# A change to a kernel

A Trainium2 kernel in Tile. Each change is traced through the code before it is run; then its result is given, and at the end why.

## The inputs

From the reference program:

~~~python
D_MODEL = 1024
BATCH = 1
SEQ = 512
DEPTH = 1
DEC_BATCH = 8
DEC_SEQ = 1
PAST_LEN = 1024
PAGE_SIZE = 128
N_HEADS = 8
HEAD_DIM = 64
KV_HEADS = 2
GQA_GROUP = N_HEADS // KV_HEADS
D_ATTN = N_HEADS * HEAD_DIM
D_CONV = D_MODEL - D_ATTN
D_KV = KV_HEADS * HEAD_DIM
CMP_BLOCK = 32
CMP_STRIDE = 16
CMP_RATIO = CMP_BLOCK // CMP_STRIDE
CMP_HIDDEN = HEAD_DIM
SLC_BLOCK = 64
SLC_TOPN = 16
N_LOCAL_BLOCKS = 2
WINDOW = 512
FORCED_SCORE = 1e4
CONV_WIDTH = 31
N_EXPERT_GROUPS = 4
EXPERTS_PER_GROUP = 8
N_EXPERTS = N_EXPERT_GROUPS * EXPERTS_PER_GROUP
D_EXPERT = 256
MOE_TOPK = 2
Q_BLOCK = 128
EPS = 1e-6
NEG_INF = -1e30
D_IN = D_ATTN + 6 * D_KV + 3 * N_HEADS + 2 * D_CONV
kernel_name = 'hymba_nsa_conformer_hmoe_step'
~~~

## The kernel

This version passes the check below. Parts that the changes do not touch are left out, as marked.

~~~python
from contextlib import ExitStack
import ml_dtypes
import numpy as np
import concourse.bass as bass
import concourse.tile as tile
from concourse import mybir
F32 = mybir.dt.float32
BF16 = mybir.dt.bfloat16
F32R = mybir.dt.float32r
I32 = mybir.dt.int32
AF = mybir.ActivationFunctionType
ALU = mybir.AluOpType
AX = mybir.AxisListType
PSUM = bass.MemoryType.PSUM
DRAM = bass.MemoryType.DRAM
NEG = -1e30
EPS = 1e-6
SEQ, D, NB, DH, NE, DE = 512, 1024, 8, 64, 32, 256
NT = SEQ + NB
CAP = 64
NF = 6
CN = 2
# ... lines 23 to 31 stand in the diff
EN, EV = 9, 1.25
NX = (7, 9, 9, 10)
AS = (4, 7, 7, 8, 8, 12, 12, 15)
WOC, WOI, FI = 2, 3, (0, 0, 0, 0)
QUEUE = "wsC sq C wsA gw new r0 r1 r2 r3"
FILL = (3, 0, 4, 5, 7, 1, 2, 2, 0, 19, 12, 1, 1, 3, 2, 1, 0, 0, 9, 2, 2, 0, 3, 2, 2, 1, 1, 4, 2, 0, 6, 3, 0, 0, 0, 1, 5, 2, 1, 0, 3, 3, 2, 1, 2, 1, 10)
PRE = (7, 2, 5)
HV = 4
OV0 = NE + HV
MAXX = 16
NBLK = OV0 + MAXX
BIG = 8192.0
# ... lines 44 to 47 left out
def _consts():
    p = np.arange(128)
# ... lines 50 to 55 left out
    n, j = p % 64, np.arange(17)
# ... lines 57 to 61 left out
    c["mnew"] = np.where(b[:, None] == np.arange(8), 0, NEG)
    c["eg"] = (p[:, None] % 32 == b[None, :])
    c["hm"] = ((p % 8)[:, None] == np.arange(8))
    c["io14"] = np.broadcast_to(np.arange(1, 15), (128, 14))
    c["cm"] = np.where(p[None, :] > p[:, None], NEG, 0)
    q = np.arange(4)[None, :, None] * 128 + p[:, None, None]
    nn = np.arange(32)[None, None, :]
    c["cmask"] = np.where((nn * 16 + 31 <= q) & (nn < 31), 0, NEG).reshape(128, 128)
# ... lines 70 to 72 left out
    for k, v in c.items():
        if v is None:
            early = n
            continue
        v = np.asarray(v, np.float32).reshape(128, -1)
# ... lines 78 to 81 left out
def _route():
    p = np.arange(128)
    e32 = np.arange(32)[None, :]
    su, al = np.zeros((128, 34)), np.zeros((128, 34))
    su[:, :32], su[:, 32], al[:, :32] = p[:, None] < e32, 1, 1
    full = lambda v: np.broadcast_to(v, (128, len(v)))
    h = {"trl": p[:, None] < p[None, :], "su": su, "al": al, "slot": full(np.arange(128) % 64), "blk": full(np.arange(NBLK)),
         "eio": full(np.arange(32)), "rev": full(64 - np.arange(32)), "thr": full(64 * np.arange(1, 9))}
    f = {"dmask": (p < NE - NF)[:, None], "half": (p // 64)[:, None] + 4 * BIG, "valid": (p < NB)[:, None],
         "inv": np.where(p < NB, 0, -1000)[:, None], "ti": full(128 * (np.arange(10) // 2) - BIG)}
    off, cols, n = {}, [], 0
    for k, v in list(h.items()) + list(f.items()):
        w = v.shape[1]
        if k in h:
            w //= 2
            v = np.ascontiguousarray(v.astype(np.float32).astype(ml_dtypes.bfloat16)).view(np.float32)
        off[k] = (n, w, k in h)
        cols.append(v.astype(np.float32))
# ... lines 100 to 103 left out
def layout(x):
# ... lines 105 to 108 left out
    p = np.arange(128)
    first = (2 * (p % 8)[:, None] + np.arange(2)).astype(np.int32)
    a["PTI"] = f(np.concatenate([np.stack([pt[2 * r + p // 64, (p // 8) % 8] for r in range(4)], 1), first], 1))
    def quarters(rows, m=32):
        v = np.zeros((4, 32, 8, 32), np.float32)
        v[:, :rows.shape[0]] = rows.reshape(-1, 8, 4, 32).transpose(2, 0, 1, 3)
        return v.reshape(128, 256)
    def rep(row):
        return quarters(np.broadcast_to(row.reshape(1, 1024), (32, 1024)))
    cc = np.concatenate([x["c_sample"], x["c_prompt"]], 0)
    ba = x["b_ada"].reshape(6, 1024)
    a["PKA"] = f(np.concatenate([quarters(cc), rep(x["norm1_g"])] + [rep(ba[i]) for i in range(6)], 1))
    wd = x["w_dw"][0].reshape(31, 4, 128).transpose(2, 0, 1).reshape(128, 124)
    col = lambda v: v.reshape(4, 128).T
    gat = x["g_attn_out"].reshape(2, 4, 64).transpose(0, 2, 1).reshape(128, 4)
    vec = np.concatenate([wd] + [col(x[k]) for k in ("b_dw", "conv_ln_g", "conv_ln_b", "g_conv_out")] + [gat], 1)
    a["PKE"] = f(np.concatenate([x["pos_cmp"][0].reshape(2, 16, 128).transpose(2, 0, 1).reshape(128, 32),
                                 x["w_cmp2"].reshape(128, 64)], 1))
    chunk = lambda v: v.reshape(8, 128, -1).transpose(1, 0, 2)
# ... lines 128 to 130 left out
    a["PKB"] = f(np.concatenate([quarters(x["x_sample"].reshape(8, 1024)), rep(x["norm2_g"]), vec], 1))
    a["PKR"] = f(np.concatenate([chunk(wr).reshape(128, 288), br], 1))
    a["GF"] = f(np.broadcast_to(x["final_g"], (128, 1024)))
    a["GFQ"] = rep(x["final_g"])
    a["SC"] = f(x["state_conv"].reshape(8, 30, 4, 128).transpose(3, 2, 0, 1).reshape(128, 960))
    a["WC1"] = f(x["w_cmp1"][0].reshape(2, 16, 128, 64).transpose(2, 0, 1, 3).reshape(128, 2048))
    a["WA"] = f(x["w_ada"][0].reshape(8, 128, 3, 2, 8, 4, 32).transpose(2, 0, 1, 5, 3, 4, 6).reshape(24, 128, 2048))
    wq = wi[:, :512].reshape(1024, 2, 4, 64).transpose(0, 2, 1, 3).reshape(1024, 512)
# ... lines 139 to 142 left out
    a["WI"] = f(np.stack([chunk(w).reshape(128, 2048) for w in pages]))
    pages = [np.concatenate([wi[:, 512 + 256 * j:768 + 256 * j], wi[:, 1280 + j:1304:3]], 1) for j in range(3)]
    a["WKV"] = f(np.stack([chunk(w).reshape(128, 2112) for w in pages]))
    wo = x["w_out"][0]
    woa = wo[:512].reshape(2, 4, 64, 2, 512).transpose(3, 0, 2, 1, 4).reshape(2, 128, 2048)
    woc = wo[512:].reshape(4, 128, 2, 512).transpose(2, 1, 0, 3).reshape(2, 128, 2048)
    a["WO"] = f(np.stack([woa[0], woc[0], woa[1], woc[1]]))
    for nm, k in (("WG", "w_gate"), ("WU", "w_up")):
        a[nm] = f(x[k][0].reshape(NE, 8, 128, 256).transpose(0, 2, 1, 3).reshape(NE * 128, 2048))
    a["WD"] = f(x["w_down"][0].reshape(NE, 2, 128, 1024).transpose(0, 2, 1, 3).reshape(NE * 128, 2048))
    a["X"] = f(x["x_prompt"].reshape(4, 128, 1024))
    a["CMP"] = f(x["cache_cmp_kv"].reshape(-1, 2048))
    a["SLC"] = f(x["cache_slc_kv"].reshape(-1, 2048))
    a["WIN"] = f(x["state_win_kv"].reshape(4, 128, 2048))
# ... lines 157 to 162 stand in the diff
    es = ExitStack()
    def pool(name, bufs=1, **kw):
        return es.enter_context(tc.tile_pool(name=name, bufs=bufs, **kw))
    V, S, G, PE, SP = nc.vector, nc.scalar, nc.gpsimd, nc.tensor, nc.sync
    cp = pool("cp")
    pg = pool("pg", NPAGE)
    e2 = pool("e2", 2)
    ps = pool("ps", 2, space=PSUM)
    dr = pool("dr", space=DRAM)
    def page(name, w=2048):
        t = pg.tile([128, PW], F32, tag="E", name=name)
        return t[:, :w]
    def small(name, n=256):
        return e2.tile([128, 264], F32, tag="a1", bufs=6, name=name)[:, :n]
    def mid(name, n=512):
        return e2.tile([128, 512], F32, tag="b2", bufs=4, name=name)[:, :n]
    def acc(name, shape=(128, 512)):
        return ps.tile(list(shape), F32, tag="A", bufs=4, name=name)
    def tps(name, shape=(128, 512)):
        return ps.tile(list(shape), F32, tag="T", bufs=2, name=name)
    def lng(name, shape=(128, 512)):
        return ps.tile(list(shape), F32, tag="O", bufs=2, name=name)
    turn = [0]
    mark = {}
    def evac(out, in_, scale=None, eng=None):
        if eng is None:
            eng = "VS"[turn[0] % 2]
            turn[0] += 1
        if eng == "S":
            mark["S"] = S.activation(out, in_, AF.Copy, scale=1.0 if scale is None else scale)
        elif scale is None:
            mark["V"] = V.tensor_copy(out, in_)
        else:
            mark["V"] = V.tensor_scalar(out, in_, scale, None, op0=ALU.mult)
    def carve(t):
        at = [0]
        def take(n):
            at[0] += n
            return t[:, at[0] - n:at[0]]
        return take
    pti = cp.tile([128, 6], I32, name="pti")
    SP.dma_start(pti, I["PTI"])
    nca, nkb = _CONST.shape[1] - _EARLY, I["PKB"].shape[1]
    CA = page("CA", nca + nkb)
    pkb = CA[:, nca:]
    CI = cp.tile([128, _EARLY], F32, name="CI")
    S.dma_start(CI, I["consts"][:, :_EARLY])
    pke = cp.tile([128, 96], F32, name="pke")
    S.dma_start(pke, I["PKE"])
    posT = pke[:, 0:32].rearrange("p (c a) -> p c a", c=2)
    w2 = pke[:, 32:96]
    wc1 = page("wc1").rearrange("p (c a f) -> p c a f", c=2, a=16)
    for h in range(2):
        for c in range(2):
            SP.dma_start(wc1[:, c].rearrange("p (r h s) f -> p h r s f", r=2, h=2)[:, h],
                         I["WC1"].rearrange("p (c r h s f) -> p c h r s f", c=2, r=2, h=2, s=4)[:, c, h])
# ... lines 219 to 227 left out
    V.scalar_tensor_tensor(cidx, pti[:, 0:4].unsqueeze(2).to_broadcast([128, 4, 2]), 16.0,
                           pti[:, 4:6].unsqueeze(1).to_broadcast([128, 4, 2]), op0=ALU.mult, op1=ALU.add)
    raw = {}
    def load_raw(kind, pr, hs=(0, 1)):
        for h in hs:
            t = page(f"{kind}{pr}{h}")
            g = G.indirect_dma_start(out=t, out_offset=None, in_=I[kind],
# ... lines 235 to 237 left out
    pka = page("pka")
    pkr = cp.tile([128, 324], F32, name="pkr")
    xpg, wa0, wiraw = [None, None], [], {}
    def early(what, k):
        if what == "C":
            load_raw("CMP", k // 2, (k % 2,))
        elif what == "A":
            wa0.append(page(f"wada0_{k}"))
            G.dma_start(wa0[k], I["WA"][k])
        elif what == "X":
            if k % 2 == 0:
                xpg[k // 2] = page(f"x{k // 2}")
            G.dma_start(xpg[k // 2][:, 1024 * (k % 2):1024 * (k % 2) + 1024], I["X"][k])
        elif what == "I":
            nm, src, n = INS[k]
            wiraw[nm] = page(nm, 8 * n)
            G.dma_start(wiraw[nm], src())
        elif what == "P":
            G.dma_start(pka[:, 0:256], I["PKA"][:, 0:256])
        elif what == "Q":
            G.dma_start(pka[:, 256:], I["PKA"][:, 256:])
        elif what == "B":
            G.dma_start(pkb, I["PKB"])
        else:
            mark["G"] = G.dma_start(CA[:, :nca], I["consts"][:, _EARLY:])
            with tc.issue_after(mark["G"].ins):
                G.dma_start(pkr, I["PKR"])
    INS = [("wkv0", lambda: I["WKV"][0], 264)] + [(f"wi{k}", lambda k=k: I["WI"][k], 256) for k in (1, 0, 3, 2)]
    count, todo = {}, list(EARLY)
    def ahead_to(n):
        while todo and len(EARLY) - len(todo) < n:
            what = todo.pop(0)
# ... lines 270 to 273 left out
    take = carve(pkb)
    xs4, g2q, vec = take(256), take(256), take(144)
# ... lines 276 to 278 left out
    take = carve(pka)
    c4, g1q, bada = take(256), take(256), take(1536)
    m4 = bada.rearrange("p (i f) -> p i f", i=6)
    mh = cp.tile([128, 8], F32, name="mh")
    G.memset(mh, -0.5)
    one = cp.tile([128, 1], F32, name="one")
    G.memset(one, 1.0)
    def rsq(out, in_, scale, eps, n, m=128):
        t = e2.tile([128, 8], F32, name="rsqt", tag="rsqt", bufs=4)
        V.tensor_scalar(t[:m, :n], in_, scale, eps, op0=ALU.mult, op1=ALU.add)
        G.tensor_tensor(out, t[:m, :n], mh[:m, :n], op=ALU.pow)
# ... lines 290 to 292 left out
    def load_ada(r, c):
        t = page(f"wada{r}_{c}")
        mark["SP"] = SP.dma_start(t, I["WA"][8 * r + c])
# ... lines 296 to 352 left out
        S.activation(th4, c4, AF.Tanh, scale=0.5)
        cs4 = small("cs4")
        V.scalar_tensor_tensor(cs4, th4, 1.0, c4, op0=ALU.add, op1=ALU.mult)
# ... lines 356 to 359 left out
    def norm_x(i):
        with tc.issue_after(mark["S"].ins):
            xt = xpg[i // 2][:, 1024 * (i % 2):1024 * (i % 2) + 1024]
# ... lines 363 to 398 left out
    for j in range(len(units) + 2):
# ... lines 400 to 405 left out
        if j == 1:
            pb = tps("pb", (128, 1))
# ... lines 408 to 442 left out
        V.tensor_tensor(lo, full, hi, op=ALU.subtract)
    def input_tile(i):
        for hh in range(2):
            p = tps("xT")
# ... lines 447 to 450 left out
            for j in range(4):
                c = 4 * hh + j
                o, s_ = full[:, 128 * j:128 * j + 128], p[:, 128 * j:128 * j + 128]
# ... lines 454 to 458 left out
    def quarter_rstd(out, x, scale, eps):
        jk = small("jks")
        st = e2.tile([128, 2], F32, name="st", tag="st")
        S.activation(jk, x, AF.Square, accum_out=st[:, 0:1])
        p = tps("qs", (128, 1))
        PE.matmul(p, sel, st[:, 0:1], start=True, stop=True)
        rsq(out, p, scale, eps, 1)
# ... lines 466 to 472 left out
        V.tensor_scalar(wdwh, wdw, 0.5, None, op0=ALU.mult)
# ... lines 474 to 497 left out
    def conv(blk):
# ... lines 499 to 502 left out
        for k in range(29, -1, -1):
            s_ = 30 - k
# ... lines 505 to 519 left out
        V.tensor_tensor(sT_, sT_, wk.unsqueeze(2).to_broadcast([128, 4, 8, 30]), op=ALU.mult)
        V.tensor_reduce(ys, sT_, axis=AX.X, op=ALU.add)
# ... lines 522 to 542 left out
        PE.matmul(p, sq, one, start=True, stop=True)
        rsq(ra[:, j, i:i + 1], p, 1.0 / 512, EPS if j == 0 else 4 * EPS, 1)
    on = c4(128)
# ... lines 546 to 666 left out
    V.tensor_scalar(gate, gate, 0.5, 0.5, op0=ALU.mult, op1=ALU.add)
# ... lines 668 to 713 left out
    for pr in range(4):
# ... lines 715 to 730 left out
    def softmax(P, gcol):
        st = e2.tile([128, 4], F32, name="sst", tag="sst", bufs=4)
        V.tensor_reduce(st[:, 0:1], P, axis=AX.X, op=ALU.max, negate=True)
        S.activation(P, P, AF.Exp, bias=st[:, 0:1], accum_out=st[:, 1:2])
# ... lines 735 to 741 left out
        for pr in range(4):
# ... lines 743 to 745 left out
        V.tensor_scalar(Pc, Pc, rc_, None, op0=ALU.mult)
# ... lines 747 to 772 left out
        V.tensor_reduce(gs, ghm, axis=AX.X, op=ALU.add)
        V.tensor_scalar(gs, gs, 0.5, 0.5, op0=ALU.mult, op1=ALU.add)
    def scores_new():
        psn = acc("psn", (128, 64))
        for pr in range(4):
# ... lines 778 to 786 left out
        for pr in range(4):
# ... lines 788 to 801 left out
        V.tensor_tensor(bw, pbw, b36, op=ALU.add)
    def compressed_prompt():
        V.memset(kcbd, 0.0)
        pk = acc("pkp", (128, 32))
# ... lines 806 to 809 left out
        pvv = acc("pvp", (32, 128))
# ... lines 811 to 813 left out
    def keys_turned(br):
        p = tps("kTp")
# ... lines 816 to 821 left out
    def scores(kind, n, mask, noff):
        P = page("Ps", 2056) if kind == "SLC" else Pwin
        todo = []
        def close():
            sb, pr, kT, pS = todo.pop(0)
            PE.matmul(pS[32 * pr:32 * pr + 32, :], qb[:, pr, :], kT, start=True, stop=True)
            if pr == 3:
                V.tensor_tensor(P[:, 512 * sb:512 * sb + 512].rearrange("p (s c) -> p s c", s=4), pS.rearrange("p (s c) -> p s c", s=4),
                                mask.unsqueeze(1).to_broadcast([128, 4, 128]), op=ALU.add)
        for sb in range(n // 4):
            pS = acc("pS")
            for pr in range(4):
                pT = tps("pT")
                for j in range(4):
                    PE.transpose(pT[:, 128 * j:128 * j + 128], row(kind, pr, 4 * sb + j)[:, 0].rearrange("p k d -> p (k d)"), ident)
                kT = mid("kT")
                evac(kT, pT, None, kte.pop(0))
                todo.append((sb, pr, kT, pS))
                if len(todo) > 2:
                    close()
                steps()
        while todo:
# ... lines 844 to 852 left out
    def mix(kind, P, n):
        for sb in range(n // 4):
            pT = tps("pT")
# ... lines 856 to 858 left out
            PT = mid("PT").rearrange("p (a b) -> p a b", a=4)
# ... lines 860 to 868 left out
    plan = [p.split() for p in PLAN.split(",")]
    assert sorted(sum(plan, [])) == sorted(T)
    def steps():
        for nm in plan.pop(0) if plan else ():
            T[nm]()
# ... lines 874 to 887 left out
    pnT = tps("pnT", (128, 128))
    PE.transpose(pnT, Pn, ident)
    PnT = mid("PnT", 128)
    evac(PnT, pnT)
    for pr in range(4):
        PE.matmul(po[32 * pr:32 * pr + 32, :], PnT[:, 32 * pr:32 * pr + 32], kvs[:, 128:256], start=False, stop=True)
    nw = O[8][0].rearrange("b (n s) c k d -> b n s (c k d)", s=8)
    for pr in range(4):
        t = raw["WIN", pr].rearrange("p s c k d -> p s (c k d)")
        SP.dma_start(nw[2 * pr:2 * pr + 2, :, 0:7].rearrange("b n s f -> (b n) s f"), t[:, 1:8])
        for b in range(2):
            SP.dma_start(nw[2 * pr + b, 0:63, 7], t[64 * b + 1:64 * b + 64, 0])
    osb = mid("osb", 128)
    evac(osb, po)
    poT = tps("poT", (128, 128))
    PE.transpose(poT, osb, ident)
    oTr, oTs = (c4(128).rearrange("p (g b) -> p g b", g=4) for _ in range(2))
# ... lines 905 to 910 left out
    V.tensor_tensor(oTs[:, :, 0:8], oTr[:, :, 0:8], gat.unsqueeze(2).to_broadcast([128, 4, 8]), op=ALU.mult)
    dbg("oTr", oTr)
    wo = {}
    def load_wo(*js):
        for j in js:
            t = page(f"wo{j}")
            SP.dma_start(t, I["WO"][j])
            wo[j] = t.rearrange("p (g n) -> p g n", g=4)
    ahead = {j: [] for j in range(NF)}
    def fetch(n):
        for j in range(NF):
            while n and len(ahead[j]) < 3:
                nm, b = ("WG", "WU", "WD")[len(ahead[j])], NE - NF + j
                t = page(f"{nm}{j}")
                SP.dma_start(t, I[nm][128 * b:128 * b + 128])
                ahead[j].append(t)
                n -= 1
    idb = cp.tile([128, 128], BF16, name="idb")
    cmb = cp.tile([128, 128], BF16, name="cmb")
    with tc.issue_after(mark["V"].ins):
        V.tensor_copy(idb, ident)
        V.tensor_copy(cmb, K("cm"))
    oTp = qT
    half = lambda t, j: t[:, 1024 * j:1024 * j + 1024]
# ... lines 935 to 940 stand in the diff
    with tc.issue_after(mark["V"].ins):
        V.tensor_copy(m5s, m4[:, 5])
        V.memset(zs, 0.0)
        V.tensor_copy(zs[:, :, 0:8], zc[:, :, 512:520])
    def out_new(j):
        pq = acc(("wsA", "wsC")[j], (128, 256))
        for n in range(2):
            for g in range(4):
                for q in range(4):
                    wv = wo[2 * n + j][:, g].rearrange("p (c r j) -> p c r j", r=4, j=32)[:, :, q]
# ... lines 951 to 956 left out
    def conv_out():
        for n in range(2):
            for i in range(4):
                p = lng("woC")
# ... lines 961 to 964 left out
                cx, xh = mid("cx"), x1[i][:, 512 * n:512 * n + 512]
                S.activation(cx, p, AF.Copy, scale=ra[:, 1, i:i + 1])
                G.tensor_tensor(cx, cx, m2b[:, 512 * n:512 * n + 512], op=ALU.mult)
                G.tensor_tensor(xh, xh, cx, op=ALU.add)
                yield
    QS = [page(f"QS{k}").bitcast(F32R).rearrange("p (g t) -> p g t", g=4) for k in range(2)]
    KS = page("KS").bitcast(F32R).rearrange("p (k r t) -> p k r t", k=2, r=2)
    KL = page("KL").bitcast(F32R)[:, 0:1024].rearrange("p (r t) -> p r t", r=2)
    V.tensor_copy(KT, KF[:, :, 0:128])
    ends = [(slice(64 * k, 64 * k + 64), slice(64 - 64 * k, 128 - 64 * k)) for k in range(2)]
    for br in range(2):
        for k, (r, r_) in enumerate(ends):
            S.activation(KS[r, k, br], KF[r, br], AF.Copy)
            S.activation(KS[r_, k, br], KF[r, br], AF.Copy)
        for k, (r, r_) in enumerate(ends):
            V.tensor_tensor(KL[r, br], KF[r, br], KS[r, k, br], op=ALU.subtract)
    def split_q(i):
        t = slice(128 * i, 128 * i + 128)
        for k, (r, r_) in enumerate(ends):
            S.activation(QS[k][r, :, t], qT[r, :, t], AF.Copy)
# ... lines 985 to 988 left out
    rt = page("rt", PW)
    take = carve(rt)
    def box(*d, half_=False):
        n = int(np.prod(d))
        t = take((n + 1) // 2).bitcast(BF16)[:, :n] if half_ else take(n)
        nm = "abcd"[:len(d)]
        return t.rearrange(f"p ({' '.join(nm)}) -> p {' '.join(nm)}", **dict(zip(nm, d))) if len(d) > 1 else t
    lg = box(5, 36)
    le, eq, eb = (e2.tile([128, 2, 32], F32, name=nm, bufs=1) for nm in ("le", "eq", "eb"))
# ... lines 998 to 1005 left out
    BO = box(3, 10, NBLK, half_=True)
# ... lines 1007 to 1009 left out
    def route_start():
        G.memset(onb, 1.0)
        V.memset(lg[:, 4], 0.0)
    order = [4, 0, 1, 2, 3]
    def first(out, x, n, m, s_):
        V.tensor_reduce(m, x, axis=AX.X, op=ALU.max)
        t = eq[:, 0, :n]
        V.scalar_tensor_tensor(t, x, m, K("rev")[:, :n], op0=ALU.is_equal, op1=ALU.mult)
        V.tensor_reduce(s_, t, axis=AX.X, op=ALU.max)
        if out is not None:
            V.tensor_scalar(out, t, s_, None, op0=ALU.is_equal)
    def choose(i):
# ... lines 1022 to 1031 left out
        V.tensor_tensor(x.rearrange("p (g e) -> p g e", g=4), lg[:, i, 4:36].rearrange("p (g e) -> p g e", g=4),
                        ng.unsqueeze(2).to_broadcast([128, 4, 8]), op=ALU.add)
# ... lines 1034 to 1039 left out
        pps[i] = tps("pps", (128, 32))
        before = order[:order.index(i)]
        for n, a in enumerate(before):
            PE.matmul(pps[i], onb, Cb[:, a, :], start=(n == 0), stop=False)
        PE.matmul(pps[i], K("trl"), Cb[:, i, :], start=(not before), stop=True)
    def place(i):
        m = eb
        V.tensor_tensor(m, OH[:, i], pps[i].unsqueeze(1).to_broadcast([128, 2, 32]), op=ALU.mult)
        r, k, r_ = rk[:, 0, 2 * i:2 * i + 2], kk[:, 2 * i:2 * i + 2], rk[:, 1, 2 * i:2 * i + 2]
        V.tensor_reduce(r, m, axis=AX.X, op=ALU.add)
        V.tensor_tensor(t8, r.unsqueeze(2).to_broadcast([128, 2, 8]), K("thr").unsqueeze(1).to_broadcast([128, 2, 8]), op=ALU.is_ge)
        V.tensor_reduce(k, t8, axis=AX.X, op=ALU.add)
        V.scalar_tensor_tensor(r_, k, -64.0, r, op0=ALU.mult, op1=ALU.add)
        for j in range(2):
            V.tensor_scalar(Rs[:, i, j], K("slot"), r_[:, j:j + 1], None, op0=ALU.is_equal)
        s3 = sel3[:, 2 * i:2 * i + 2]
        V.tensor_scalar(s3[:, :, 0], k, 0.0, None, op0=ALU.is_equal)
        V.tensor_scalar(s3[:, :, 1], k, 1.0, None, op0=ALU.is_equal)
        V.tensor_scalar(s3[:, :, 2], k, 2.0, -1.0, op0=ALU.is_ge, op1=ALU.mult)
        V.tensor_tensor(OH3[:, 2 * i:2 * i + 2], OH[:, i].unsqueeze(2).to_broadcast([128, 2, 3, 32]),
                        s3.unsqueeze(3).to_broadcast([128, 2, 3, 32]), op=ALU.mult)
# ... lines 1061 to 1063 left out
    def new_rows():
        V.tensor_scalar(pqs[:, 0], pqs[:, 0], ra[:, 0, 4:5], None, op0=ALU.mult)
        V.scalar_tensor_tensor(x1s, pqs[:, 1], ra[:, 1, 4:5], pqs[:, 0], op0=ALU.mult, op1=ALU.add)
        V.tensor_tensor(x1s, x1s, m4[:, 2], op=ALU.mult)
        V.tensor_tensor(x1s, x1s, xs4, op=ALU.add)
        dbg("x1s", x1s)
        quarter_rstd(rs2[:, 4:5], x1s, 1.0 / D, EPS)
        h2s = small("h2s")
        V.scalar_tensor_tensor(h2s, x1s, rs2[:, 4:5], m4[:, 4], op0=ALU.mult, op1=ALU.mult)
# ... lines 1073 to 1076 left out
        h2sT = small("h2sT")
        V.transpose(h2sT, h2s)
        ql_ = plg[4] = tps("plg", (128, 36))
        for c in range(8):
            PE.matmul(ql_[:32, :], h2sT[:, 32 * c:32 * c + 32], wrg[:, c, :], start=(c == 0), stop=(c == 7))
        V.tensor_tensor(wA, wrg, A2T.unsqueeze(2).to_broadcast([128, 8, 36]), op=ALU.mult)
# ... lines 1083 to 1088 left out
    def project(i, n):
        pA = lng("woA")
# ... lines 1091 to 1093 left out
        xh = x1[i][:, 512 * n:512 * n + 512]
        V.scalar_tensor_tensor(xh, pA, ra[:, 0, i:i + 1], xh, op0=ALU.mult, op1=ALU.add)
        SP.dma_start(xrow[128 * i:128 * i + 128, 512 * n:512 * n + 512], xh)
        S.activation(mid("sqx"), xh, AF.Square, scale=1.0 / 32, accum_out=ss2[:, 2 * i + n:2 * i + n + 1])
        yield
        p = tps("h2T")
        for j in range(4):
            PE.transpose(p[:, 128 * j:128 * j + 128], xh[:, 128 * j:128 * j + 128], ident)
        xT = mid("x1T")
        evac(xT, p, eng="S")
        yield
        plg[i] = tps("plg", (128, 36))
        for c in range(4):
            PE.matmul(plg[i], xT[:, 128 * c:128 * c + 128], wA[:, 4 * n + c, :], start=(c == 0), stop=(c == 3))
        if n == 0:
            S.activation(lg[:, i], plg[i], AF.Copy)
    def rows(i):
# ... lines 1111 to 1113 left out
        V.scalar_tensor_tensor(rs2[:, i:i + 1], ss2[:, 2 * i:2 * i + 1], EPS, ss2[:, 2 * i + 1:2 * i + 2], op0=ALU.add, op1=ALU.add)
        G.tensor_tensor(rs2[:, i:i + 1], rs2[:, i:i + 1], mh[:, 0:1], op=ALU.pow)
        h2 = h2b[i % 2]
        hop = S.activation(h2, x1[i], AF.Copy, scale=rs2[:, i:i + 1])
        G.tensor_tensor(h2, h2, A2b, op=ALU.mult)
        G.tensor_tensor(h2, h2, B2b, op=ALU.add)
        SP.dma_start(hrow[128 * i:128 * i + 128, :], h2)
# ... lines 1121 to 1124 left out
    def stats_new():
        sqs = mid("sqs").rearrange("p (g r b) -> p g r b", g=4, r=4)
        S.activation(sqs, oTr.unsqueeze(2).to_broadcast([128, 4, 4, 32]), AF.Square)
        f = fold(sqs.rearrange("p g r b -> p g (r b)"), G)
# ... lines 1129 to 1131 left out
    def gate_wo():
        for n in range(2):
            G.tensor_tensor(wo[2 * n], wo[2 * n], m2b[:, 512 * n:512 * n + 512].unsqueeze(1).to_broadcast([128, 4, 512]), op=ALU.mult)
            yield
    ready = set()
    def queue():
        for nm in QUEUE.split():
            need, g = {"wsC": ("C", lambda: out_new(1)), "wsA": ("A", lambda: out_new(0)), "C": ("C", conv_out), "sq": ("C", stats_new),
                       "gw": ("A", gate_wo), "new": ("A", new_rows),
                       "r0": (0, lambda: rows(0)), "r1": (1, lambda: rows(1)), "r2": (2, lambda: rows(2)), "r3": (3, lambda: rows(3))}[nm]
            while need not in ready:
                yield False
            for _ in g():
                yield True
    fills, hooks = queue(), list(FILL)
    def fill(n=None):
        if n is None:
            n = hooks.pop(0)
        for _ in range(n):
            if not next(fills, False):
                break
    later = []
    for i in range(4):
        if i < 3:
# ... lines 1156 to 1161 stand in the diff
            pqs = pqs[:, 0:512].rearrange("p (j f) -> p j f", j=2)
            SP.dma_start(m2b, mrow[0:1, :].to_broadcast([128, 1024]))
            x1p = [page("x1a"), page("x1b")]
            x1 = [half(x1p[i // 2], i % 2) for i in range(4)]
            for a in range(4):
                SP.dma_start(x1[a], I["X"][a])
            ready.add("C")
        if i == WOI:
            load_wo(0, 2)
            for v, r in ((A2b, 4), (B2b, 3)):
                SP.dma_start(v, mrow[r - 2:r - 1, :].to_broadcast([128, 1024]))
# ... lines 1173 to 1176 left out
        oT = lng("oT")
        for br in (1, 2):
            P = [page("P").rearrange("p (g t) -> p g t", g=4) for _ in range(2)]
            st = [e2.tile([128, 3, 4], F32, name="ast", tag="ast", bufs=6) for _ in range(2)]
            for h0 in range(0, 4, nh):
                pS = [acc("pSp"), acc("pSp")]
                for g in range(h0, h0 + nh):
                    o = (g - h0) * L
                    for k in range(2):
                        r, q_ = slice(64 * k, 64 * k + 64), slice(128 * i, 128 * i + 128)
# ... lines 1187 to 1194 left out
                for k in range(2):
                    V.tensor_reduce(st[k][:, 0, h0:h0 + nh], pS[k][:, :nh * L].rearrange("p (h l) -> p h l", h=nh),
                                    axis=AX.X, op=ALU.max, negate=True)
                for k in range(2):
                    for g in range(h0, h0 + nh):
                        o = (g - h0) * L
                        S.activation(P[k][:, g, :L], pS[k][:, o:o + L], AF.Exp, bias=st[k][:, 0, g:g + 1], accum_out=st[k][:, 1, g:g + 1])
            for k in range(2):
                V.reciprocal(st[k][:, 2], st[k][:, 1])
                V.tensor_tensor(st[k][:, 2], st[k][:, 2], gate[:, br, i, 4 * k:4 * k + 4], op=ALU.mult)
                for g in range(4):
                    if g == 3:
                        S.activation(P[k][:, g, :L], P[k][:, g, :L], AF.Copy, scale=st[k][:, 2, g:g + 1])
                    else:
                        V.tensor_scalar(P[k][:, g, :L], P[k][:, g, :L], st[k][:, 2, g:g + 1], None, op0=ALU.mult)
            for kt in range(i + 1):
                PT = []
                for k in range(2):
                    pT = tps("pTp")
                    for g in range(4):
                        PE.transpose(pT[:, 128 * g:128 * g + 128], P[k][:, g, 128 * kt:128 * kt + 128], ident)
                    PT.append(mid("PTp"))
# ... lines 1217 to 1225 left out
        pC = acc("pC", (128, 4, 2, 32))
        for g in range(4):
            PE.matmul(pC[:, g].rearrange("p k n -> p (k n)"), qT[:, g, 128 * i:128 * i + 128], kcbd, start=True, stop=True)
        Pc = small("Pcp").rearrange("p (k g n) -> p k g n", k=2, g=4)
        Pf = Pc.rearrange("p k g n -> p (k g) n")
        V.tensor_tensor(Pc, pC.rearrange("p g k n -> p k g n"),
                        K("cmask")[:, 32 * i:32 * i + 32].unsqueeze(1).unsqueeze(1).to_broadcast([128, 2, 4, 32]), op=ALU.add)
        st = e2.tile([128, 3, 8], F32, name="cst", tag="cst", bufs=2)
        V.tensor_reduce(st[:, 0], Pf, axis=AX.X, op=ALU.max)
        V.tensor_tensor(Pf, Pf, st[:, 0].unsqueeze(2).to_broadcast([128, 8, 32]), op=ALU.subtract)
        S.activation(Pf, Pf, AF.Exp)
        V.tensor_reduce(st[:, 1], Pf, axis=AX.X, op=ALU.add)
        V.reciprocal(st[:, 2], st[:, 1])
        V.tensor_tensor(st[:, 2], st[:, 2], gate[:, 0, i], op=ALU.mult)
        if i == 0:
            V.tensor_scalar(st[:, 2], st[:, 2], K("v31"), None, op0=ALU.mult)
        V.tensor_tensor(Pf, Pf, st[:, 2].unsqueeze(2).to_broadcast([128, 8, 32]), op=ALU.mult)
        for k in range(2):
            pT = tps("pTc", (32, 4, 128))
            for g in range(4):
                PE.transpose(pT[:, g, :], Pc[:, k, g, :], ident)
            PT = mid("PTc")
            evac(PT[:32].rearrange("p (g t) -> p g t", g=4), pT)
            PE.matmul(oT[64 * k:64 * k + 64, :], Vcp[0:32, 64 * k:64 * k + 64], PT[:32], start=False, stop=True)
        sq = mid("sqo").rearrange("p (g t) -> p g t", g=4)
        oTv = oT.rearrange("p (g t) -> p g t", g=4)
        S.activation(sq, oTv, AF.Square)
        V.tensor_tensor(oTp[:, :, 128 * i:128 * i + 128], oTv, gat.unsqueeze(2).to_broadcast([128, 4, 128]), op=ALU.mult)
        later.append(lambda i=i, f=fold(sq, G, small("sqf", 128)): row_stats(0, i, f))
# ... lines 1255 to 1263 left out
    pct = tps("pct", (32, 1))
    pcb = acc("pcb", (128, 32))
# ... lines 1266 to 1275 left out
    px = acc("px", (128, 3, 33))
    col = lambda k: hl[:, k:k + 1].to_broadcast([32, 128])
    PE.matmul(px[:, 0, :], col(0), K("su")[:32, :33], start=True, stop=True)
    PE.matmul(px[:, 1, :], col(1), K("su")[:32, :33], start=True, stop=False)
    PE.matmul(px[:, 1, :], col(0), K("al")[:32, :33], start=False, stop=True)
    PE.matmul(px[:, 2, :], col(2), K("su")[:32, :33], start=True, stop=True)
# ... lines 1282 to 1284 left out
    D_, P_ = slice(0, NE - NF), slice(NE - NF, NE)
    with tc.issue_after(mark["V"].ins):
# ... lines 1287 to 1293 left out
    V.tensor_tensor(w, w, hB, op=ALU.mult)
    V.tensor_tensor(w, w, ql[:, :32], op=ALU.add)
    pos = cp.tile([128, 32], F32, name="pos")
    with tc.issue_after(mark["V"].ins):
# ... lines 1298 to 1302 left out
    V.scalar_tensor_tensor(ov, rh, float(HV), nx, op0=ALU.min, op1=ALU.subtract)
    V.scalar_tensor_tensor(w, T[:, 0], 1.0 - OV0, ov[:, :32], op0=ALU.add, op1=ALU.add)
    V.tensor_tensor(w, w, hB, op=ALU.mult)
    V.scalar_tensor_tensor(T[:, 1], w, float(OV0), ov[:, :32], op0=ALU.add, op1=ALU.subtract)
    V.scalar_tensor_tensor(T[:, 2], ov[:, :32], 1.0 - OV0, hB, op0=ALU.add, op1=ALU.add)
    V.tensor_tensor(OH3, OH3, T.unsqueeze(1).to_broadcast([128, 10, 3, 32]), op=ALU.mult)
    bk = box(10)
    V.tensor_reduce(bk, OH3.rearrange("p a f e -> p a (f e)"), axis=AX.X, op=ALU.add)
    V.tensor_tensor(bk, bk, kk, op=ALU.add)
    V.tensor_tensor(BO[:, 0], K("blk").unsqueeze(1).to_broadcast([128, 10, NBLK]), bk.unsqueeze(2).to_broadcast([128, 10, NBLK]), op=ALU.is_equal)
    S.activation(BO[:, 1], BO[:, 0], AF.Copy, scale=K("pio"))
    V.tensor_tensor(BO[:, 2], BO[:, 0], K("ti").unsqueeze(2).to_broadcast([128, 10, NBLK]), op=ALU.mult)
    pb = acc("ptb", (128, 3, NBLK))
    for f in (1, 2):
        for a in range(10):
            PE.matmul(pb[:, 0, :], Rs[:, a // 2, a % 2], BO[:, f, a], start=(f == 1 and a == 0), stop=(f == 2 and a == 9))
    gix = cp.tile([128, NBLK // 2], I32, name="gix")
    six = cp.tile([128, NBLK], I32, name="six")
    wtb = cp.tile([128, NBLK], F32, name="wtb")
    ge = pb[:, 0].rearrange("p (a s) -> p a s", s=2)
    for s_ in range(2):
        gi = V.tensor_scalar(gix[64 * s_:64 * s_ + 64], ge[64 * s_:64 * s_ + 64, :, s_], BIG, None, op0=ALU.add)
    rest = ExitStack()
    rest.enter_context(tc.issue_after(gi.ins))
    pe = eb[0:32, 0]
    V.tensor_tensor(pe, pos[0:32], ident[0:32, 0:32], op=ALU.mult)
    V.tensor_reduce(t8[0:32, 0, 0:1], pe, axis=AX.X, op=ALU.add)
    V.tensor_scalar(pe[:, :NE - NF], K("eio")[0:32, NF:32], t8[0:32, 0, 0:1], None, op0=ALU.is_equal)
    pex = tps("pex", (1, NE - NF))
    PE.matmul(pex, K("pio")[0:32], pe[:, :NE - NF], start=True, stop=True)
    exi = cp.tile([1, NE - NF], I32, name="exi")
    V.tensor_copy(exi, pex)
    for a in range(5):
        PE.matmul(pb[:, 1, :], Rs[:, a, 1], BO[:, 0, 2 * a + 1], start=(a == 0), stop=(a == 4))
    t6 = box(NBLK)
# ... lines 1338 to 1343 stand in the diff
    S.activation(lg[:, :, 0:4], lg[:, :, 0:4], AF.Exp)
    V.tensor_reduce(sm[:, 3], lg[:, :, 0:4], axis=AX.X, op=ALU.add)
    V.tensor_tensor(sm[:, 4], sm[:, 2], sm[:, 1], op=ALU.subtract)
    S.activation(sm[:, 4], sm[:, 4], AF.Exp)
    V.scalar_tensor_tensor(sm[:, 5], sm[:, 4], 1.0, sm[:, 3], op0=ALU.add, op1=ALU.mult)
    w2 = rk[:, 0].rearrange("p (i j) -> p i j", j=2)
    V.reciprocal(w2[:, :, 0], sm[:, 5])
    V.tensor_tensor(w2[:, :, 1], w2[:, :, 0], sm[:, 4], op=ALU.mult)
    for f in range(3):
        h_ = box(10, half_=True)
# ... lines 1354 to 1356 left out
        F = BO[:, 1 + f] if f < 2 else small("F2", 5 * NBLK).bitcast(BF16).rearrange("p (a b) -> p a b", a=10)
        V.tensor_tensor(F, BO[:, 0], h_.unsqueeze(2).to_broadcast([128, 10, NBLK]), op=ALU.mult)
        for a in range(10):
            lastw = PE.matmul(pb[:, 2, :], Rs[:, a // 2, a % 2], F[:, a], start=(f == 0 and a == 0), stop=(f == 2 and a == 9))
    V.tensor_copy(wtb, pb[:, 2])
    xe = small("xe", MAXX * 16).bitcast(BF16).rearrange("p (a b) -> p a b", b=32)
    xr = small("xr", 2 * MAXX).rearrange("p (a b) -> p a b", a=2)
    xi = K("blk")[:, :MAXX]
    V.tensor_scalar(ov, ov, -1.0, None, op0=ALU.mult)
    V.tensor_tensor(xe, ov[:, 0:32].unsqueeze(1).to_broadcast([128, MAXX, 32]), xi.unsqueeze(2).to_broadcast([128, MAXX, 32]), op=ALU.is_le)
# ... lines 1367 to 1377 left out
    xg, xTs = [A2b, B2b], h2b
    m5h, mt = (cp.tile([128, 512], F32, name=nm, tag=tg) for nm, tg in (("m5h", "c3"), ("mt", "c4")))
    for h in range(2):
        SP.dma_start(m5h[64 * h:64 * h + 64], mrow[3:4, 512 * h:512 * h + 512].to_broadcast([64, 512]))
    def at(W):
        g, u, d = W
        return g.rearrange("p (c f) -> p c f", c=8), u.rearrange("p (c f) -> p c f", c=8), d.rearrange("p (c n) -> p c n", c=2)
    def weights(j):
        if j < NF:
            return at(ahead[j])
        e = nc.values_load(exi[0:1, j - NF:j - NF + 1], engines=[mybir.EngineType.SP], min_val=0, max_val=NE - 1,
                           skip_runtime_bounds_check_because="the positions are a permutation of the experts")
        W = [page(f"eg{j}"), page(f"eu{j}"), page(f"ed{j}")]
        for t, nm in zip(W, ("WG", "WU", "WD")):
            SP.dma_start(t, I[nm][bass.ds(e * 128, 128)])
        return at(W)
    def left(x):
        W = spare[x % len(spare)]
        for t, nm in zip(W, ("WG", "WU", "WD")):
            G.indirect_dma_start(out=t, out_offset=None, in_=I[nm],
                                 in_offset=bass.IndirectOffsetOnAxis(ap=xix[:, x:x + 1], axis=0), bounds_check=NE * 128 - 1, oob_is_err=False)
        return at(W)
    def gather(pr):
        G.indirect_dma_start(out=xg[pr % 2], out_offset=None, in_=hrow[:, :],
                             in_offset=bass.IndirectOffsetOnAxis(ap=gix[:, pr:pr + 1], axis=0), bounds_check=NT - 1, oob_is_err=False)
    def turned(pr, hh):
# ... lines 1404 to 1410 stand in the diff
                c = 4 * hh + j
                chain[0] = PE.transpose(p[:, 128 * j:128 * j + 128], x[:, 128 * c:128 * c + 128], ident)
# ... lines 1413 to 1419 stand in the diff
            for c, (h, w) in ((c, hw) for c in cs for hw in enumerate(W[:2])):
                chain[0] = PE.matmul(pgus[b][64 * h:64 * h + 64, :], xT[:, c, 64 * s_:64 * s_ + 64], w[:, c, :], start=(c == 0), stop=(c == 7))
# ... lines 1422 to 1428 stand in the diff
        pT = tps("hTp", (128, 2, 64))
        with in_turn():
            for c in range(2):
                chain[0] = PE.transpose(pT[:, c, :], hd[64:128, 128 * c:128 * c + 128], ident[64:128, 64:128])
        hTs_[b] = small("hTe", 128).rearrange("p (c t) -> p c t", c=2)
        evac(hTs_[b], pT, eng="V")
    def down(b, wd):
        hT_ = hTs_.pop(b)
        pd = acc("pd")
# ... lines 1438 to 1446 stand in the diff
            tc.declare_no_dep(st.ins, o.ins, reason="rows of other slots")
# ... lines 1448 to 1458 stand in the diff
            if before:
                flip(before[0])
            up(b, W, range(UP, 8))
            if b % 2 and n + 1 < len(blocks):
                turned(b // 2 + 1, 0)
            hidden(b)
            if before:
                down(*before)
# ... lines 1467 to 1476 stand in the diff
    todo = []
    for j in range(NE):
# ... lines 1479 to 1550 stand in the diff
        S.dma_start(oq[:, :, q], fs[32 * q:32 * q + 8].rearrange("p (c j) -> p c j", c=8))
    es.close()
_OUTS = [(1, 512, 1024), (8, 1, 1024), (1, 1, 512, 2, 2, 64), (1, 1, 512, 2, 2, 64), (1, 1, 512, 2, 2, 64),
         (1, 1, 30, 512), (1, 8, 1, 2, 2, 64), (1, 8, 1, 2, 2, 64), (1, 8, 512, 2, 2, 64), (1, 8, 30, 512)]
def kernel(**inputs):
    import concourse.bacc as _bacc
    from concourse.bass_utils import run_bass_kernel_spmd as _run
    nc = _bacc.Bacc("TRN2", target_bir_lowering=False, num_devices=1)
    arrays, ins, outs = {}, {}, []
    for name, a in layout(inputs).items():
        arrays[f"in_{name}"] = a
        ins[name] = nc.dram_tensor(f"in_{name}", a.shape, mybir.dt.from_np(a.dtype), kind="ExternalInput").ap()
    for i, shape in enumerate(_OUTS):
        outs.append(nc.dram_tensor(f"out_{i}", shape, F32, kind="ExternalOutput").ap())
    with tile.TileContext(nc) as tc:
        body(tc, ins, outs)
    r = _run(nc, [arrays], core_ids=[0])
    return tuple(r.results[0][f"out_{i}"] for i in range(len(_OUTS)))
~~~

## The check

Each version is built for the chip and then run in the instruction-level simulator with its race detector on. The run must end, and the outputs must be finite and agree with the reference within bounds. A version can fail by a data race, a semaphore race, a deadlock, NaN or inf, wrong values, a read of memory that it has not written, or a refusal by the build. The simulator fills memory that was never written with NaN and refuses most reads of bytes that still belong to an earlier tile. Tile gives a tile its slot at its first write; tiles of one tag take their slots in the order in which the code first writes them, while other ready work may be reordered; a deadlock over slots is found when the kernel is built.

## Change 1, to the kernel above

~~~diff
--- before.py
+++ after.py
@@ -23,9 +23,7 @@
 AL, AG = (2, 3, 2, 0, 0, 0), 1
 LA, JV = 1, 2
 KTE = "VSSSSVVSSSSSSSVSSSSVVSSS"
-GF_ = ()
-ORD, ISS = "t0 t1 f0 t2 f1 s t3 q f2 f3", "fsq"
-GT, TH, TF = (), (1, 1, 1, 2), (1, 1, 1, 2)
+TF = (1, 1, 1, 2)
 PLAN = ",c0,spread gn im sel,,,c1,k0 n cp,,,mc,,sn n3 n1 n0 n2,k1 rw,,,nq,,,,,,,,,,,,,cs,"
 LU = (13, 15, 17)
 EARLY = "CPXCACAXACAXCXAAICACAQCBIKI"
@@ -157,6 +155,7 @@
     a["STC"] = f(x["state_conv"].reshape(8, 30, 512))
     a["consts"] = _CONST
     a["RC"] = _RC
+    a["IO"] = np.arange(544, dtype=np.float32).reshape(1, 544)
     return a
 def body(tc, I, O, dbg=lambda *a: None):
     nc = tc.nc
@@ -935,6 +934,8 @@
     hrow = dr.tile([NT, 1024], F32, name="hrow")
     xrow = dr.tile([SEQ, 1024], F32, name="xrow")
     yrow = dr.tile([4 * NT, 512], F32, name="yrow")
+    zr = cp.tile([128, 256], F32, name="zr")
+    G.memset(zr, 0.0)
     m5s = cp.tile([128, 256], F32, name="m5s")
     x1s = cp.tile([128, 256], F32, name="x1s", tag="c2")
     zs = e2.tile([128, 4, 32], F32, name="zs", bufs=1)
@@ -1156,6 +1157,7 @@
             split_q(i + 1)
         if i == WOC:
             load_wo(1, 3)
+            SP.dma_start(yrow.rearrange("(p a) (g f) -> p (a g) f", p=104, f=256), zr[:104].unsqueeze(1).to_broadcast([104, 40, 256]))
             w1_, w2_ = page("mA"), page("mB")
             (m2b, A2b), (B2b, pqs) = [(half(t, 0), half(t, 1)) for t in (w1_, w2_)]
             h2b = [m2b, pqs]
@@ -1338,6 +1340,8 @@
     V.tensor_scalar(t6, pb[:, 1], 2.0, K("half"), op0=ALU.mult, op1=ALU.add)
     V.scalar_tensor_tensor(six, pb[:, 0], 4.0, t6, op0=ALU.mult, op1=ALU.add)
     fl = cp.tile([128, 2, NBLK], F32, name="fl")
+    tk = cp.tile([128, 2], F32, name="tk")
+    V.tensor_scalar(tk, pb[:, 0, OV0 - 2:OV0], BIG, None, op0=ALU.add)
     V.tensor_scalar(fl[:, 0], pb[:, 0], SEQ - BIG, None, op0=ALU.is_lt)
     V.tensor_scalar(fl[:, 1], pb[:, 0], SEQ - BIG, None, op0=ALU.is_ge)
     V.tensor_tensor(lg[:, :, 0:4], lg[:, :, 0:4], sm[:, 0].unsqueeze(2).to_broadcast([128, 5, 4]), op=ALU.subtract)
@@ -1404,7 +1408,7 @@
         if hh == 0 and pr + 1 not in asked:
             gather(pr + 1)
         x = xg[pr % 2]
-        xT = xTs[pr % 2].rearrange("p (c t) -> p c t", c=8)
+        xT = (xTs if pr < OV0 // 2 else xTl)[pr % 2].rearrange("p (c t) -> p c t", c=8)
         p = tps("xTp")
         with in_turn():
             for j in range(4):
@@ -1413,7 +1417,7 @@
         evac(xT[:, 4 * hh:4 * hh + 4].rearrange("p a b -> p (a b)"), p)
     def up(b, W, cs):
         s_ = b % 2
-        xT = xTs[b // 2 % 2].rearrange("p (c t) -> p c t", c=8)
+        xT = (xTs if b < OV0 else xTl)[b // 2 % 2].rearrange("p (c t) -> p c t", c=8)
         if b not in pgus:
             pgus[b] = acc("pgu", (128, 256))
         with in_turn():
@@ -1422,7 +1426,7 @@
     def hidden(b):
         pgu = pgus.pop(b)
         hd = hds[b] = small("hd")
-        S.activation(hd[64:128], pgu[0:64], AF.Silu)
+        silu[0] = S.activation(hd[64:128], pgu[0:64], AF.Silu)
         V.tensor_tensor(hd[64:128], pgu[64:128], hd[64:128], op=ALU.mult)
     def flip(b):
         hd = hds.pop(b)
@@ -1438,9 +1442,11 @@
         with in_turn():
             for c, h in ((0, 0), (0, 1), (1, 0), (1, 1)):
                 chain[0] = PE.matmul(pd[64 * h:64 * h + 64, :], hT_[:, c, :], wd[:, c, 512 * h:512 * h + 512], start=(c == 0), stop=(c == 1))
-        ot = mid("ot")
+        ot = held[:, b - OV0 + 2] if OV0 - 2 <= b < OV0 else mid("ot")
         V.tensor_scalar(mt, m5h, fl[:, 0, b:b + 1], fl[:, 1, b:b + 1], op0=ALU.mult, op1=ALU.add)
         V.scalar_tensor_tensor(ot, pd, wtb[:, b:b + 1], mt, op0=ALU.mult, op1=ALU.mult)
+        if OV0 - 2 <= b < OV0:
+            return
         st = G.indirect_dma_start(out=yrow[:, :], out_offset=bass.IndirectOffsetOnAxis(ap=six[:, b:b + 1], axis=0), in_=ot, in_offset=None,
                                   bounds_check=4 * NT - 1, oob_is_err=False)
         for o in scat:
@@ -1448,11 +1454,10 @@
         scat.append(st)
     def in_turn():
         return tc.issue_after(chain[0].ins) if chain[0] is not None else ExitStack()
-    def run(blocks, asks):
-        before = None
+    def run(blocks, before=None, end=True):
         for n, (b, W) in enumerate(blocks):
             W = W()
-            if n == 0:
+            if n == 0 and b % 2 == 0:
                 turned(b // 2, 0)
                 turned(b // 2, 1)
             up(b, W, range(0, UP))
@@ -1467,10 +1472,12 @@
             if b % 2 and n + 1 < len(blocks):
                 turned(b // 2 + 1, 1)
             before = b, W[2]
+        if not end:
+            return before
         flip(before[0])
         down(*before)
     pgus, hds, hTs_, scat = {}, {}, {}, []
-    chain = [lastw]
+    chain, silu = [lastw], [None]
     asked = {0, OV0 // 2, NBLK // 2}
     gather(0)
     fetch(3 * NF - sum(PRE) - sum(FI))
@@ -1479,72 +1486,95 @@
         hold = {}
         for _ in range(2 if NF <= j < NF + HV else 1):
             todo.append((len(todo), lambda j=j, hold=hold: hold.setdefault(0, hold.get(0) or weights(j))))
-    run(todo, asked)
+    before, W = run(todo[:-1], end=False), todo[-1][1]()
     gfq = cp.tile([128, 256], F32, name="gfq", tag="c1")
     with tc.issue_after(mark["S"].ins):
         S.dma_start(gfq, I["GFQ"])
-    gfb = page("gf")[:, 0:1024]
+    gfb = page("gf")
+    gfb, held = gfb[:, 0:1024], gfb[:, 1024:2048].rearrange("p (b f) -> p b f", b=2)
     SP.dma_start(gfb, I["GF"])
-    xt = [page("xt0"), page("xt1")]
+    take = carve(page("oh"))
+    io, oh = take(544), take(1088).rearrange("p (b t) -> p b t", b=2)
+    SP.dma_start(io, I["IO"].to_broadcast([128, 544]))
+    xt = [half(p, j) for p in (page("xt0"), page("xt1")) for j in range(2)]
     for i in range(4):
-        SP.dma_start(half(xt[i // 2], i % 2), xrow[128 * i:128 * i + 128])
-    spare = [[page(f"sg{j}"), page(f"su{j}"), page(f"sd{j}")] for j in range(3)]
+        SP.dma_start(xt[i], xrow[128 * i:128 * i + 128])
+    spare = [[page(f"sg{j}"), page(f"su{j}"), page(f"sd{j}")] for j in range(2)]
+    xTl = page("xTl")
+    xTl = [half(xTl, 0), half(xTl, 1)]
     nxv = nc.values_load(nxi[0:1, 0:1])
     with tc.If(nxv > 0):
         chain[0] = None
         gather(OV0 // 2)
-        run([(b, lambda b=b: left(b - OV0)) for b in range(OV0, NBLK)], asked)
+        run([(b, lambda b=b: left(b - OV0)) for b in range(OV0, NBLK)])
     ry = yrow.rearrange("(t a) f -> t (a f)", a=4)
+    for j in range(2):
+        for i in range(4):
+            G.dma_start(xt[i], ry[128 * i:128 * i + 128, 1024 * j:1024 * j + 1024], accum_op=ALU.add)
+    ysq = mid("ysq").rearrange("p (a f) -> p a f", a=2)
+    V.memset(ysq, 0.0)
+    for q in range(4):
+        SP.dma_start(ysq[32 * q:32 * q + 8].rearrange("p a (c j) -> p (a c) j", c=8),
+                     ry[512:520].rearrange("b (x r j) -> b x r j", r=4, j=32)[:, :, q])
+    chain[0] = None
+    for b in range(2):
+        V.tensor_scalar(oh[:, b], io, tk[:, b:b + 1], None, op0=ALU.is_equal)
+    run([(OV0 - 1, lambda: W)], before)
     ssf = cp.tile([128, 8], F32, name="ssf")
     rsf = cp.tile([128, 8], F32, name="rsf")
-    ysq = mid("ysq").rearrange("p (a f) -> p a f", a=2)
-    V.memset(ysq, 0.0)
-    yt = [page(f"yt{i}") for i in range(4)]
-    for i in range(4):
-        for j in range(2):
-            SP.dma_start(half(yt[i], j), ry[128 * i:128 * i + 128, 1024 * j:1024 * j + 1024])
-        if i == 1:
-            for q in range(4):
-                SP.dma_start(ysq[32 * q:32 * q + 8].rearrange("p a (c j) -> p (a c) j", c=8),
-                             ry[512:520].rearrange("b (x r j) -> b x r j", r=4, j=32)[:, :, q])
     fs = small("fs")
+    jy = xTl[0]
+    parts = [slice(64 * h, 64 * h + 64) for h in range(2)]
     def total(i):
-        t, t1, x = half(yt[i], 0), half(yt[i], 1), half(xt[i // 2], i % 2)
-        (G if i in GT else V).tensor_tensor(x, x, t, op=ALU.add)
-        n = 1024 // TH[i]
-        for h in range(TH[i]):
-            c = slice(n * h, n * h + n)
-            op = V.tensor_tensor(t[:, c], x[:, c], t1[:, c], op=ALU.add)
-            S.activation(t1[:, c], t[:, c], AF.Square, scale=1.0 / 32, accum_out=ssf[:, 2 * i + h:2 * i + h + 1])
-        r = rsf[:, i:i + 1]
-        if TH[i] == 2:
-            V.scalar_tensor_tensor(r, ssf[:, 2 * i:2 * i + 1], EPS, ssf[:, 2 * i + 1:2 * i + 2], op0=ALU.add, op1=ALU.add)
-        else:
-            V.tensor_scalar(r, ssf[:, 2 * i:2 * i + 1], EPS, None, op0=ALU.add)
-        G.tensor_tensor(r, r, mh[:, 0:1], op=ALU.pow)
-        return op
+        p = [acc("py") for _ in range(2)]
+        with in_turn():
+            for b, h in ((0, 0), (0, 1), (1, 0), (1, 1)):
+                chain[0] = PE.matmul(p[h], oh[parts[h], b, 128 * i:128 * i + 128], held[parts[h], b], start=(b == 0), stop=(b == 1))
+        for h in range(2):
+            xh = xt[i][:, 512 * h:512 * h + 512]
+            V.tensor_tensor(xh, p[h], xh, op=ALU.add)
+        r, s_ = rsf[:, i:i + 1], ssf[:, i:i + 1]
+        S.activation(jy, xt[i], AF.Square, scale=1.0 / 32, accum_out=s_)
+        V.tensor_scalar(s_, s_, EPS, None, op0=ALU.add)
+        if i < 3:
+            G.tensor_tensor(r, s_, mh[:, 0:1], op=ALU.pow)
+            return
+        t = e2.tile([128, 2], F32, name="rt2", tag="st")
+        S.activation(t[:, 0:1], s_, AF.Sqrt)
+        V.reciprocal(t[:, 1:2], t[:, 0:1])
+        V.scalar_tensor_tensor(t[:, 0:1], s_, t[:, 1:2], t[:, 1:2], op0=ALU.mult, op1=ALU.mult)
+        V.tensor_scalar(t[:, 0:1], t[:, 0:1], -0.5, 1.5, op0=ALU.mult, op1=ALU.add)
+        V.tensor_tensor(r, t[:, 0:1], t[:, 1:2], op=ALU.mult)
     def final(i):
         n = 1024 // TF[i]
         for h in range(TF[i]):
             c = slice(n * h, n * h + n)
-            t = half(yt[i], 0)[:, c]
-            if i in GF_:
-                S.activation(t, t, AF.Copy, scale=rsf[:, i:i + 1])
-                G.tensor_tensor(t, t, gfb[:, c], op=ALU.mult)
-            else:
-                V.scalar_tensor_tensor(t, t, rsf[:, i:i + 1], gfb[:, c], op0=ALU.mult, op1=ALU.mult)
-            SP.dma_start(O[0][0, 128 * i:128 * i + 128, c], t)
+            V.scalar_tensor_tensor(xt[i][:, c], xt[i][:, c], rsf[:, i:i + 1], gfb[:, c], op0=ALU.mult, op1=ALU.mult)
+            SP.dma_start(O[0][0, 128 * i:128 * i + 128, c], xt[i][:, c])
     def sample():
-        G.tensor_tensor(fs, ysq[:, 0], ysq[:, 1], op=ALU.add)
-        G.tensor_tensor(fs, fs, m5s, op=ALU.mult)
-        G.tensor_tensor(fs, fs, x1s, op=ALU.add)
-    op = None
-    for nm in ORD.split():
-        with tc.issue_after(op.ins) if op is not None and nm[0] in ISS else ExitStack():
-            r = (sample() if nm == "s" else quarter_rstd(rsf[:, 4:5], fs, 1.0 / D, EPS) if nm == "q" else
-                 total(int(nm[1])) if nm[0] == "t" else final(int(nm[1])))
-        if nm[0] == "t":
-            op = r
+        p = tps("pfs", (128, 256))
+        with in_turn():
+            for q in range(4):
+                for h in range(2):
+                    for b in range(2):
+                        hv = held[parts[h], b].rearrange("p (c r j) -> p c r j", r=4, j=32)[:, :, q]
+                        chain[0] = PE.matmul(p[32 * q:32 * q + 32, 128 * h:128 * h + 128], oh[parts[h], b, 512:544], hv, start=(b == 0), stop=(b == 1))
+        V.tensor_tensor(fs, ysq[:, 0], ysq[:, 1], op=ALU.add)
+        V.tensor_tensor(fs, fs, p, op=ALU.add)
+        V.tensor_tensor(fs, fs, m5s, op=ALU.mult)
+        V.tensor_tensor(fs, fs, x1s, op=ALU.add)
+    with tc.issue_after(silu[0].ins):
+        S.activation(rsf[:, 5:6], one, AF.Sqrt)
+    total(0)
+    total(1)
+    final(0)
+    total(2)
+    final(1)
+    sample()
+    total(3)
+    final(2)
+    quarter_rstd(rsf[:, 4:5], fs, 1.0 / D, EPS)
+    final(3)
     V.scalar_tensor_tensor(fs, fs, rsf[:, 4:5], gfq, op0=ALU.mult, op1=ALU.mult)
     oq = O[1].rearrange("b t (c r j) -> (b t) c r j", r=4, j=32)
     for q in range(4):
~~~

### Trace

1. The diff in order.
   - Constants: `GF_`, `ORD`, `ISS`, `GT` and `TH` go. `TF` stays.
   - Input `IO` holds 0..543 in shape [1,544].
   - `zr` [128,256] is new and zeroed on GpSimd.
   - At `i == WOC` a SyncE DMA zeroes all of `yrow`.
   - `tk` [128,2] is read from `pb[:, 0, 34:36]`.
   - `turned` and `up` use `xTl` for blocks of 36 and above. `hidden` records `silu[0]`.
   - `down` puts blocks 34 and 35 in `held` (second half of page `gf`) and skips their scatter.
   - `run` takes `before` and `end`. The first run covers 0..34, the `If` follows, then block 35.
   - The tail has page `oh`, four halves `xt`, two spare weight sets instead of three, page `xTl`, accumulating DMAs into `xt`, and one-hot matmuls in `total` (tag A) and `sample` (tag T).
   - The rstd of tile 3 goes through Sqrt and a Newton step.

2. Zero fill. `yrow` is 2080 x 512. With p=104, a=20 and g=2 it becomes [104, 40, 256], which is 1,064,960 elements, equal to 2080*512. The source repeats with step 0, which a DMA source may do. `G.memset(zr, 0.0)` precedes it. Is every scatter behind the fill? The scatters of `down` write the same DRAM tile, and `declare_no_dep` names only earlier scatters. The first scatter waits for the fill on the GpSimd queue, and later ones are issued behind that wait. The fill has landed before any of them.

3. Block walk. The experts number 32 and HV=4 are doubled, so `todo` holds 36 = OV0 entries, and `todo[:-1]` is 0..34.
   - n=0: `turned(0,*)`.
   - n=17, b=17: `turned(9,*)`.
   - n=33, b=33: n+1=34 < 35, so `turned(17,*)` runs. Block 34 uses it and `before=(34, W[2])` is returned.
   - Final run: b=35 is odd, so no `turned`. `up` reads `xTs[17 % 2]`, still pair 17 because the `If` blocks write `xTl`.
   - `flip(34)`, `down(34)`, `flip(35)` and `down(35)` then all run, so both `held` halves are written before `total(0)`.

4. Does `hds[34]` survive the `If`? It holds one of six `a1` slots. Inside, `hd` and `hTe` of consecutive blocks need a few more and are released as the blocks pass. `ysq` holds one of four `b2` slots, while the final run takes no `mid`, since `ot` is in `held`. Nothing waits on itself. For pages, `gf`, `oh`, `xt0`, `xt1`, `xTl` and six spares make 11, with `W` and `ed` of block 34 live as well. The value of `NPAGE` is in omitted lines, so that sum is not formed.

5. Values. A filled slot gives `pb[:,0] = token - BIG`, so `tk` is the token; an empty one gives 8192, outside `io`, so its one-hot row is zero. Could an empty row of `held` carry NaN into 0 * NaN? The gather leaves older bytes in `xg`, which are `A2b`/`B2b` data or earlier rows, all written, and `wtb` is 0. The row is finite. `Rs` repeats slots modulo 64, so partitions 64..127 carry the same tokens as 0..63, while `held[64:128]` carries columns 512..1023. That matches `parts[h]`. Sample tokens 512..519 fall in `io[512:544]`, and tokens 520..543 match nothing.

6. Accumulating DMAs. They are issued from GpSimd, as the Trainium skill's DMA page requires for accumulation. `xt[i]` is written by SyncE, then accumulated for j=0 and j=1. These are three tracked writes to one tile, so each waits for the one before. The page's warning about two accumulates in flight on the same bytes is met by those waits. `ysq` is memset, then filled from rows 512..519.

7. Elementwise operands. `tensor_tensor(xh, p[h], xh)` and `tensor_tensor(fs, fs, p)` have one PSUM input each. `jy` is `xTl[0]`, a junk output. `t` has tag `st` with the same shape as `quarter_rstd`'s `st`. `rsf[:, 5:6]` reads `one`, set early. For tile 3, y = 1/sqrt(s) and y*(1.5 - 0.5*s*y*y) is the proper Newton step.

8. `total`. For h=0 the operands start at partition 0 with K=64, and for h=1 at partition 64 with K=64, so these are two row tiles. Their outputs are `p[0]` and `p[1]`, two tag A tiles, each [128,512] fp32 = one whole bank. Different row tiles write different banks. The b=0 start and b=1 stop of each group stay in its own bank, though the groups are issued one after the other.

9. `sample`. `p = tps("pfs", (128, 256))` is 1 KiB per partition, one bank. Trip q=0, h=0: b=0 and b=1 read partitions 0..63 and write `p[0:32, 0:128]`. Trip q=0, h=1: b=0 and b=1 read partitions 64..127 and write `p[0:32, 128:256]`. Middle trip q=2 does the same at partitions 64..95, and last trip q=3, h=1 writes `p[96:128, 128:256]`. Do the start flags hurt? The h=1 start clears bits of the quadrant, but the h=0 group has already ended, so its data stays. Values are right if the writes are serial.

10. Are they serial? The stationary is `oh[parts[h], b, 512:544]` (64 rows, 32 columns). The second matmul of h=0 lies in array rows 0..63 and the first of h=1 in rows 64..127, so they share no array rows and are adjacent in the queue. `in_turn()` wraps only the issue order of the whole loop after the previous chain; between trips there is no completion wait. The Trainium skill's PSUM page states that two TensorE writes from different row tiles of one tiling mode into one bank x quadrant collide, with an error at four or more fp32 columns; here there are 128. The automatic dependency tracking gives two TensorE instructions queue order only, which is stated to be insufficient across row tiles. Nothing in the printed lines separates h=0 from h=1.

11. Do other printed matmuls mix row tiles in one bank? The flip transposes all read 64..127, `pex` and `px` read 0..31, and attention `pS[k]` has a bank per k. `sample` is the only place that does.

12. Forecast. Block order, tokens, zero fill and accumulation hold. The fault met is in `sample`: K=64 matmuls on row tiles 0 and 64 write one bank and quadrant of `pfs` with no wait between them, on every schedule. That is a PSUM bank conflict. What remains uncertain is whether the detector models row tiles, and the unseen `NPAGE`.

Verdict before the run: it fails with a data race (chance of passing: 40 in 100).

### Result

The version deadlocked.

~~~text
DeadlockException: Deadlock detected!
Tile hd_6467 (needed by I-6422, BassTileConditionalBlock from kernel.py::1506) is waiting for a slot of tag 'a1' of pool 'e2' (bufs=6); only 1 of that tag's slots is held (by hd_6373), but this control-flow block can't start until as many are free as its body uses.
If the tiles on a line above must be live at the same time, raise bufs= for their tag or give some of them another tag.
  line 1595, in kernel: with tile.TileContext(nc) as tc:
~~~

## Why change 1 failed

Another version passed the same check. Against the failing version:

~~~diff
--- before.py
+++ after.py
@@ -1425,7 +1425,7 @@
                 chain[0] = PE.matmul(pgus[b][64 * h:64 * h + 64, :], xT[:, c, 64 * s_:64 * s_ + 64], w[:, c, :], start=(c == 0), stop=(c == 7))
     def hidden(b):
         pgu = pgus.pop(b)
-        hd = hds[b] = small("hd")
+        hd = hds[b] = zr if b == OV0 - 2 else small("hd")
         silu[0] = S.activation(hd[64:128], pgu[0:64], AF.Silu)
         V.tensor_tensor(hd[64:128], pgu[64:128], hd[64:128], op=ALU.mult)
     def flip(b):
@@ -1552,15 +1552,16 @@
             V.scalar_tensor_tensor(xt[i][:, c], xt[i][:, c], rsf[:, i:i + 1], gfb[:, c], op0=ALU.mult, op1=ALU.mult)
             SP.dma_start(O[0][0, 128 * i:128 * i + 128, c], xt[i][:, c])
     def sample():
-        p = tps("pfs", (128, 256))
+        p = [lng("pfs", (128, 128)) for _ in range(2)]
         with in_turn():
             for q in range(4):
                 for h in range(2):
                     for b in range(2):
                         hv = held[parts[h], b].rearrange("p (c r j) -> p c r j", r=4, j=32)[:, :, q]
-                        chain[0] = PE.matmul(p[32 * q:32 * q + 32, 128 * h:128 * h + 128], oh[parts[h], b, 512:544], hv, start=(b == 0), stop=(b == 1))
+                        chain[0] = PE.matmul(p[h][32 * q:32 * q + 32], oh[parts[h], b, 512:544], hv, start=(b == 0), stop=(b == 1))
         V.tensor_tensor(fs, ysq[:, 0], ysq[:, 1], op=ALU.add)
-        V.tensor_tensor(fs, fs, p, op=ALU.add)
+        for h in range(2):
+            V.tensor_tensor(fs[:, 128 * h:128 * h + 128], p[h], fs[:, 128 * h:128 * h + 128], op=ALU.add)
         V.tensor_tensor(fs, fs, m5s, op=ALU.mult)
         V.tensor_tensor(fs, fs, x1s, op=ALU.add)
     with tc.issue_after(silu[0].ins):
~~~

The message decides the rule: a control-flow block cannot start until as many slots of a tag are free as its body uses. The tag is `'a1'`, six slots, set by `tag="a1", bufs=6` in `small`.

The first run is `before, W = run(todo[:-1], end=False), todo[-1][1]()`. Its last trip is block 34. `hidden(34)` executes `hd = hds[b] = small("hd")`, and `if not end: return before` leaves before `flip(before[0])`. The next reader of that tile is `flip(34)` in `run([(OV0 - 1, lambda: W)], before)`, after the `If`. So `hd_6373` (likely this tile) holds one slot throughout the block.

The body of `with tc.If(nxv > 0):` runs blocks 36 to 51. Each takes `small("hd")` and `small("hTe", 128)`, 32 tiles of the tag in all, so it likely uses all six slots. Five are free. The slot held is released only by instructions that come after the block, so the block never starts.

The repair's `zr if b == OV0 - 2` puts block 34's `hd` in `zr`, a [128,256] tile of pool `cp`, which takes no `a1` slot. Nothing of that tag stays live over the `If`. This cures the cycle. The zero fill has a different use of `zr`, much earlier, and Tile orders the later write behind that read.

On a chip. The build stops while the instructions are being ordered, so no program exists and nothing reaches a chip.

The trace in hindsight. Step 4 is wrong. It asked whether `hds[34]` survives the `If`, found the tile live across it, then closed with "released as the blocks pass" and "Nothing waits on itself". That assumed slots inside the `If` are handed out one tile at a time. An `If` is scheduled as one discrete unit, so its whole need has to be free at the start. The printed code gave the numbers: `bufs=6`, 32 requests from blocks 36 to 51, and one `hd` whose reader stands after the block.

Step 12 is wrong in its ranking: a deadlock at build time comes before any PSUM conflict.

Step 8 is wrong in its last clause. The loop in `total` runs over `((0, 0), (0, 1), (1, 0), (1, 1))` as `b, h`, so the h=0 and h=1 groups are interleaved and both are open at once, not issued one after the other. Its conclusion holds all the same, because each group has its own bank.

Steps 9 and 10 named a second fault: K=64 matmuls on rows 0 and 64 writing one bank and quadrant of `pfs`. The Trainium skill's PSUM page supports the hazard; this version's outcome on it is not run. The passing version does not have it: `p = [lng("pfs", (128, 128)) for _ in range(2)]` gives each row tile its own PSUM tile.

To carry over. When a change moves work past a Tile `If`, list each tile written before the block and read after it, and compare its tag's `bufs` with the slots that the block's body uses plus those held.
